# A change to a kernel

A Trainium2 kernel in Tile. Each change is traced through the code before it is run; then its result is given, and at the end why.

## The inputs

From the reference program:

~~~python
D_MODEL = 1024
BATCH = 1
SEQ = 1024
DEPTH = 1
HEAD_DIM = 64
RWKV_HEADS = 8
RWKV_WIDTH = RWKV_HEADS * HEAD_DIM
ATT_HEADS = 8
ATT_WIDTH = ATT_HEADS * HEAD_DIM
IDX_HEADS = 8
IDX_DIM = 64
DECAY_RANK = 64
AAA_RANK = 64
GATE_RANK = 128
MAX_TOPK = 256
Q_BLOCK = 128
ROPE_THETA = 10000.0
D_FF = ((8 * D_MODEL // 3 + 255) // 256) * 256
NORM_EPS = 1e-6
LNX_EPS = 64e-5
RWKV_COLS = 3 * RWKV_WIDTH + DECAY_RANK + AAA_RANK + GATE_RANK
ATT_COLS = 3 * ATT_WIDTH
IDX_COLS = IDX_HEADS * IDX_DIM + IDX_DIM + IDX_HEADS
GATE_COLS = 2 * D_MODEL
IN_COLS = RWKV_COLS + ATT_COLS + IDX_COLS + GATE_COLS
kernel_name = "hybrid_rwkv7_dsa_gated_block"
_drawn_inputs = setup_inputs
def setup_inputs(seed: int = 0) -> dict:
    key = jax.random.key(seed)
    ks = jax.random.split(key, 24)
    nrm = lambda k, shape, s: jax.random.normal(k, shape, jnp.float32) * s
    return {
        "x": jax.random.normal(ks[0], (BATCH, SEQ, D_MODEL), jnp.float32),
        "norm1_g": 1.0 + nrm(ks[1], (D_MODEL,), 0.05),
        "w_in": nrm(ks[2], (D_MODEL, IN_COLS), D_MODEL ** -0.5),
        "tshift_mu": jax.random.uniform(ks[3], (RWKV_COLS,), jnp.float32),
        "w_decay_up": nrm(ks[4], (DECAY_RANK, RWKV_WIDTH), 0.5 * DECAY_RANK ** -0.5),
        "w0": nrm(ks[5], (RWKV_WIDTH,), 0.5),
        "a_up": nrm(ks[6], (AAA_RANK, RWKV_WIDTH), 0.5 * AAA_RANK ** -0.5),
        "a0": nrm(ks[7], (RWKV_WIDTH,), 0.5),
        "g_up": nrm(ks[8], (GATE_RANK, RWKV_WIDTH), GATE_RANK ** -0.5),
        "k_k": 0.85 + nrm(ks[9], (RWKV_WIDTH,), 0.05),
        "k_a": 1.0 + nrm(ks[10], (RWKV_WIDTH,), 0.05),
        "r_k": nrm(ks[11], (RWKV_HEADS, HEAD_DIM), 0.1),
        "lnx_g": 1.0 + nrm(ks[12], (RWKV_WIDTH,), 0.05),
        "lnx_b": nrm(ks[13], (RWKV_WIDTH,), 0.01),
        "w_o_rwkv": nrm(ks[14], (RWKV_WIDTH, D_MODEL), RWKV_WIDTH ** -0.5),
        "w_o_att": nrm(ks[15], (ATT_WIDTH, D_MODEL), ATT_WIDTH ** -0.5),
        "w_out": nrm(ks[16], (D_MODEL, D_MODEL), D_MODEL ** -0.5),
        "norm2_g": 1.0 + nrm(ks[17], (D_MODEL,), 0.05),
        "w_ffn_in": nrm(ks[18], (D_MODEL, 2 * D_FF), D_MODEL ** -0.5),
        "w_ffn_out": nrm(ks[19], (D_FF, D_MODEL), D_FF ** -0.5),
        "normf_g": 1.0 + nrm(ks[20], (D_MODEL,), 0.05),
    }
def setup_inputs(seed=0):
    import zlib
    import numpy as np
    out = dict(_drawn_inputs(seed))
    spreads = {}
    factors = {'w_decay_up': 2.862, 'k_k': 50.771, 'k_a': 2.728, 'lnx_g': 3.531, 'lnx_b': 25.071}
    for name, (base, spread) in spreads.items():
        noise = np.random.default_rng([zlib.crc32(name.encode()), seed]).standard_normal(out[name].shape)
        drawn = base * np.exp(spread * noise) if base else spread * noise
        out[name] = __import__('jax').numpy.asarray(drawn.astype(out[name].dtype))
    for name, factor in factors.items():
        out[name] = (out[name] * factor).astype(out[name].dtype)
    return out
~~~

## The kernel

This version passes the check below. Parts that the changes do not touch are left out, as marked.

~~~python
import math
from collections import deque
from contextlib import ExitStack, nullcontext
import numpy as np
import concourse.bass as bass
import concourse.tile as tile
from concourse import mybir
from concourse._compat import with_exitstack
F32 = mybir.dt.float32
F32R = mybir.dt.float32r
BF16 = mybir.dt.bfloat16
I32 = mybir.dt.int32
I16 = mybir.dt.int16
U16 = mybir.dt.uint16
I8 = mybir.dt.int8
AF = mybir.ActivationFunctionType
ALU = mybir.AluOpType
AX = mybir.AxisListType
D = 1024
S = 1024
HT = 512
NFF = 22
GROUPS = [(0, 8), (8, 8), (16, 6)]
TOPK = 256
C1 = math.exp(-0.5)
NEG = -3.0e38
BIG = 1.0e30
CT_R, CT_K, CT_V, CT_WA, CT_GD = 0, 4, 8, 12, 13
CT_Q, CT_AK, CT_AV = 14, 18, 22
CT_IQ, CT_IK = 26, 30
CT_GA, CT_GB = 31, 39
NCT = 47
P_N1, P_N2, P_NF, P_MU, P_W0, P_A0, P_KK, P_KA, P_LG, P_LB, P_RK = 0, 8, 16, 24, 38, 42, 46, 50, 54, 58, 62
NPAR = 66
K_ID, K_ONE, K_CAUS = range(3)
@with_exitstack
def block_kernel(ctx: ExitStack, tc: tile.TileContext, ins: dict, outT: bass.AP, outR: bass.AP, stop=None, dbg=None):
    nc = tc.nc
    V, A, G, T, SY = nc.vector, nc.scalar, nc.gpsimd, nc.tensor, nc.sync
    cp = ctx.enter_context(tc.tile_pool(name="cp", bufs=1))
    wp = ctx.enter_context(tc.tile_pool(name="wp", bufs=2))
    tp = ctx.enter_context(tc.tile_pool(name="tp", bufs=4))
    dp = ctx.enter_context(tc.tile_pool(name="dp", bufs=1, space=bass.MemoryType.DRAM))
    psA = ctx.enter_context(tc.tile_pool(name="psA", bufs=3, space=bass.MemoryType.PSUM))
    psM = ctx.enter_context(tc.tile_pool(name="psM", bufs=5, space=bass.MemoryType.PSUM))
    par = cp.tile([128, NPAR], F32, name="par")
    omu = cp.tile([128, 14], F32, name="omu")
    rsk = cp.tile([128, 2, 4], F32, name="rsk")
    kc = cp.tile([128, 2, 128], F32, name="kc")
    state = cp.tile([128, 4, 64], F32, tag="S", name="S", bufs=2)
    G.dma_start(kc, ins["consts"][:, 0:2, :])
    ident, ones = kc[:, K_ID, :], kc[:, K_ONE, :]
    A.dma_start(par, ins["params"])
    V.tensor_scalar(omu, par[:, P_MU:P_MU + 14], -1.0, 1.0, op0=ALU.mult, op1=ALU.add)
    hb = cp.tile([128, 16], F32, name="hb")
    V.tensor_scalar(hb[:, 0:8], par[:, P_W0:P_W0 + 8], 0.5, None, op0=ALU.mult)
    V.tensor_scalar(hb[:, 8:12], par[:, P_KA:P_KA + 4], 0.5, None, op0=ALU.mult)
    V.tensor_scalar(hb[:, 12:16], par[:, P_KA:P_KA + 4], -0.5, 1.0, op0=ALU.mult, op1=ALU.add)
    mhalf = cp.tile([128, 16], F32, name="mhalf")
    V.memset(mhalf, -0.5)
    widx = cp.tile([128, 8, 8], F32, name="widx")
    halo = cp.tile([128, 14], F32, name="halo")
    smp = ctx.enter_context(tc.tile_pool(name="smp", bufs=1, side="right"))
    smp.tile([128, 48], F32, name="edge")
    def scratch(name, shape):
        return [dp.tile(shape, F32, name=f"{name}{h}") for h in range(2)]
    d_rw = {ct: dp.tile([n, 128, S], F32, name=f"d_rw{ct}")
# ... lines 68 to 77 left out
    d_s = dp.tile([4, 2, HT], F32, name="d_s")
    d_bs = [dp.tile([2, 4, 256], F32, name=f"d_bs{q}") for q in range(4)]
    d_n = [dp.tile([64, 32, 32], F32, name=f"d_n{q}") for q in range(4)]
    d_w = [dp.tile([64, 32, 32], F32, name=f"d_w{q}") for q in range(4)]
    def acc():
        return psA.tile([128, HT], F32, tag="acc", name="acc")
    def mix():
        return psM.tile([128, HT], F32, tag="mix", name="mix")
    def tmp():
        return tp.tile([128, HT], F32, tag="tmp", name="tmp")
    def split(hi, lo, x):
        A.activation(hi, x, AF.Copy)
        V.tensor_tensor(lo, x, hi.bitcast(F32), op=ALU.subtract)
    wq = [SY]
    def raw_weights(src, nk=8):
        st = wp.tile([128, nk, 128], F32, tag="wst", name="wst", bufs=3)
        wq[0].dma_start(st, src)
        return st
    def weights(src, nk=8, rush=True, st=None, pool=None):
        with tc.high_priority() if rush else nullcontext():
            if st is None:
                st = raw_weights(src, nk)
            hi, lo = ((pool or wp).tile([128, nk, 128], F32R, tag=tag, name=tag, bufs=8 if pool else None)
                      for tag in ("whi", "wlo"))
            split(hi, lo, st)
        return hi, lo
    def mm3(ps, w, act, nk=8, wk=0, ak=0, tok=None):
        whi, wlo = w
        ahi, alo = act
        tok = slice(0, HT) if tok is None else tok
        for k in range(nk):
            T.matmul(ps, whi[:, wk + k, :], ahi[:, ak + k, tok], start=k == 0, stop=False)
            T.matmul(ps, whi[:, wk + k, :], alo[:, ak + k, tok], start=False, stop=False)
            if k % 2:
                yield 4
        for k in range(nk):
            T.matmul(ps, wlo[:, wk + k, :], ahi[:, ak + k, tok], start=False, stop=k == nk - 1)
            if k % 4 == 3 or k == nk - 1:
                yield k % 4 + 1
    def mm3_last(pss, ws, act, nk, tok=slice(0, HT), within=False):
        ahi, alo = act
        def terms(i, ks, js=range(3)):
            ps, (whi, wlo) = pss[i], ws[i]
            for j in js:
                w, a = ((whi, ahi), (wlo, ahi), (whi, alo))[j]
                for k in ks:
                    T.matmul(ps, w[:, k, :], a[:, k, tok], start=k == 0 and j == 0, stop=k == nk - 1 and j == 2)
                yield len(ks)
# ... lines 126 to 135 left out
    fill = deque()
    credit = [0]
    def pump(n):
        credit[0] += n
        while credit[0] > 0 and fill:
            try:
                credit[0] -= abs(next(fill[0]))
            except StopIteration:
                fill.popleft()
        if not fill:
            credit[0] = 0
    beside = [None]
    def ticks(n, m):
        for i in range(m):
            pump(n * (i + 1) // m - n * i // m)
            next(beside[0], None)
    def run(*gens):
        for g in gens:
            for _ in g:
                pass
    def run_over(gen):
        for n in gen:
            if n < 0:
                pump(-n)
# ... lines 160 to 176 left out
    def act_tiles(pool, tag, tags=None):
        hi, lo = ((tags or (f"{tag}hi", f"{tag}lo"))[i] for i in range(2))
        return (pool.tile([128, 8, HT], F32R, tag=hi, name=f"{tag}hi"),
                pool.tile([128, 8, HT], F32R, tag=lo, name=f"{tag}lo"))
    def opened(side, name, **kw):
        stack = ExitStack()
        return stack, stack.enter_context(tc.tile_pool(name=name, bufs=1, side=side, reuse_waits="tile", **kw))
    class Rms:
        def __init__(self, h, tok=slice(0, HT)):
            self.h, self.tok, self.n = h, tok, (tok.stop - tok.start) // 128
            self.acc = tp.tile([128, HT], F32, tag="sacc", name="sacc", bufs=2)
        def add(self, k):
            n = 128 * self.n
            if k == 0:
                A.activation(self.acc[:, :n], self.h[:, 0, self.tok], AF.Square)
            else:
                sq = tmp()
                A.activation(sq[:, :n], self.h[:, k, self.tok], AF.Square)
                V.tensor_tensor(self.acc[:, :n], self.acc[:, :n], sq[:, :n], op=ALU.add)
        def columns(self, rs2=None):
            ss, n = mix(), self.n
            for t in range(n):
                T.matmul(ss[:, 2 * t:2 * t + 2], self.acc[:, t * 128:(t + 1) * 128], ones[:, 0:2],
                         start=True, stop=True)
            rs = cp.tile([128, 4], F32, tag="rs", name="rs", bufs=1)
            V.tensor_scalar(rs[:, :n], ss[:, 0:2 * n:2], 1.0 / D, 1e-6, op0=ALU.mult, op1=ALU.add)
            if rs2 is None:
                rs2 = cp.tile([128, 4], F32, tag="rs2", name="rs2", bufs=1)
            G.tensor_tensor(rs2[:, :n], rs[:, :n], mhalf[:, :n], op=ALU.pow)
            self.rs2 = rs2
        def spread(self):
            rb = mix()
            for t in range(self.n):
                T.matmul(rb[:, t * 128:(t + 1) * 128], self.rs2[:, t:t + 1].to_broadcast([128, 128]), ident,
                         start=True, stop=True)
            return rb[:, :128 * self.n]
        def row(self):
            rb = self.spread()
            row = tp.tile([128, HT], F32, tag="sacc", name="row", bufs=2)
            A.activation(row, rb, AF.Copy)
            return row
    def gsplit(hi, lo, x, gcol):
        g = par[:, gcol:gcol + 1]
        A.activation(hi, x, AF.Copy, scale=g)
        V.scalar_tensor_tensor(lo, x, g, hi.bitcast(F32), op0=ALU.mult, op1=ALU.subtract)
    def load_x(half, h, js):
        src = ins["xT"][:, half * HT:(half + 1) * HT].rearrange("(k p) t -> p k t", p=128)
        for j in js:
            SY.dma_start(h[:, j, :], src[:, j, :])
    rows = [None, None]
    def proj(ct, us, out, off=0):
        w = weights(ins["w_in"][ct])
        for half, u in enumerate(us):
            ps = acc()
            o = off if half == 0 else 0
            yield from mm3(ps[:, :HT - o], w, u, tok=slice(o, HT))
            out(half, ps)
    def stage(pool, dt=F32):
        return pool.tile([128, 2, HT], dt, tag="stg", name="stg", bufs=2)
    def shifted(st, half, ct, x):
        mu = par[:, P_MU + ct:P_MU + ct + 1]
        s, y = st[:, half, :], tmp()
        V.tensor_tensor(y, x, rows[half], op=ALU.mult)
        A.activation(s, y, AF.Copy, scale=omu[:, ct:ct + 1])
        V.scalar_tensor_tensor(s[:, 1:], y[:, :HT - 1], mu, s[:, 1:], op0=ALU.mult, op1=ALU.add)
        if half == 0:
            V.tensor_copy(halo[:, ct:ct + 1], y[:, HT - 1:HT])
        else:
            V.scalar_tensor_tensor(s[:, 0:1], halo[:, ct:ct + 1], mu, s[:, 0:1], op0=ALU.mult, op1=ALU.add)
    def swapped(x):
        return x.rearrange("p (n s t) -> p n s t", s=2, t=64)
    def proj_rwkv(us, pj, groups):
        for g0, n in groups:
            for j in range(n):
                st = stage(pj)
                yield from proj(g0 + j, us, lambda half, ps: shifted(st, half, g0 + j, ps))
                if g0 in (CT_R, CT_K, CT_V) and j % 2:
                    d, t = (swapped(x) for x in (d_rw[g0][j], st.rearrange("p h t -> p (h t)")))
                    for i in range(2):
                        SY.dma_start(d[:, :, i, :], t[:, :, 1 - i, :])
                else:
                    SY.dma_start(d_rw[g0][j], st.rearrange("p h t -> p (h t)"))
    def rope_a(cs, ps, half, off=0, scale=1.0):
        n, t0 = HT - off, half * HT + off
        ab = tmp(), tmp()
        for i in range(2):
            V.scalar_tensor_tensor(ab[i][:, :n], ps[:, :n], scale, cs[:, i, t0:t0 + n], op0=ALU.mult, op1=ALU.mult)
        return ab
    def rope_b(cs, ps, ab, pj, dst, half, off=0, scale=1.0):
        n, t0 = HT - off, half * HT + off
        for i, op in ((1, ALU.subtract), (0, ALU.add)):
            u, d = tmp(), ab[1 - i]
            V.scalar_tensor_tensor(u[:, :n], ps[:, :n], scale, cs[:, i, t0:t0 + n], op0=ALU.mult, op1=ALU.mult)
            V.tensor_tensor(d[:, :n], d[:, :n], u[:, :n], op=op)
            st = stage(pj, F32R)
            split(st[:, 0, :n], st[:, 1, :n], d[:, :n])
            for rows_, d in dst:
                SY.dma_start(d[:, :, :, off:].rearrange("i h (p s) t -> s (h p) i t", s=2)[1 - i],
                             st[rows_, :, :n].bitcast(F32))
    def proj_rope(ct, us, pj, cs, dst, scale=1.0, off=0, acc=acc):
        wa, wb = weights(ins["w_in"][ct]), weights(ins["w_in"][ct + 1])
        for half, u in enumerate(us):
            o = off if half == 0 else 0
            ps = acc()
            yield from mm3(ps[:, :HT - o], wa, u, tok=slice(o, HT))
            ab = rope_a(cs, ps, half, o, scale)
            ps = acc()
            yield from mm3(ps[:, :HT - o], wb, u, tok=slice(o, HT))
            rope_b(cs, ps, ab, pj, dst(half), half, o, scale)
    def rope_one(cs, x, half):
        c = slice(half * HT, (half + 1) * HT)
        dst, s = tmp(), tmp()
        A.activation(s[0:32, :], x[32:64, :], AF.Copy, scale=-1.0)
        A.activation(s[32:64, :], x[0:32, :], AF.Copy)
        V.tensor_tensor(dst[0:64, :], x[0:64, :], cs[0:64, 0, c], op=ALU.mult)
        V.tensor_tensor(s[0:64, :], s[0:64, :], cs[0:64, 1, c], op=ALU.mult)
        V.tensor_tensor(dst[0:64, :], dst[0:64, :], s[0:64, :], op=ALU.add)
        return dst
    def first(us, xp, pj, cp2, cs):
        hs = [xp[half].tile([128, 8, HT], F32, tag=f"h{half}", name="h") for half in range(2)]
# ... lines 297 to 303 left out
        ws = [tuple(wp.tile([128, 8, 128], F32R, tag=tag, name=tag) for tag in ("whi", "wlo")) for _ in range(2)]
        sqs, raws = [], []
        for half, h in enumerate(hs):
# ... lines 307 to 328 left out
            raw = cp2.tile([128, HT], F32, tag=f"raw{half}", name="raw")
            A.activation(raw, pss[0], AF.Copy)
            wa = cp2.tile([128, HT], F32, tag=f"wa{half}", name="wa")
            A.activation(wa, pss[1], AF.Copy)
            raws.append((raw, wa))
        def scale(half):
            rows[half] = sqs[half].row()
            for i in range(2):
                c = cs[:, i, half * HT:(half + 1) * HT]
                V.tensor_tensor(c, c, rows[half], op=ALU.mult)
        def shift():
            st = stage(pj)
            for half in range(2):
                shifted(st, half, CT_WA, raws[half][1])
            SY.dma_start(d_rw[CT_WA][0], st.rearrange("p h t -> p (h t)"))
        def rest():
            for half in range(2):
                ik = rope_one(cs, raws[half][0], half)
                kst = stage(pj, F32R)
                split(kst[0:64, 0, :], kst[0:64, 1, :], ik[0:64, :])
                for i in range(2):
                    SY.dma_start(d_ik[half].rearrange("c (p s) t -> s p c t", s=2)[i],
                                 kst[32 * i:32 * i + 32, :, :].bitcast(F32))
# ... lines 352 to 361 left out
        for half, o in enumerate((off, 0)):
# ... lines 363 to 369 left out
        for half in range(2):
# ... lines 371 to 378 left out
    def proj_v(us, pj):
        def flip(raw, half, j):
            pt = mix()
            for t in range(4):
                T.transpose(pt[:, t * 128:(t + 1) * 128], raw[:, t * 128:(t + 1) * 128], ident)
            st = stage(pj)
            for t in range(4):
                A.activation(st[:, 0, t * 128:(t + 1) * 128], pt[:, t * 128:(t + 1) * 128], AF.Copy,
                             scale=rsk[:, half, t:t + 1])
            SY.dma_start(d_v[half][:, :, j * 128:(j + 1) * 128].rearrange("t p c -> p t c"),
                         st[:, 0, :].rearrange("p (t c) -> p t c", t=4))
        prev = []
        for j in range(4):
            def out(half, ps):
                if len(prev) > 1:
                    flip(*prev.pop(0))
                raw = tmp()
                A.activation(raw, ps, AF.Copy)
                prev.append((raw, half, j))
# ... lines 398 to 402 left out
    def proj_qk(us, pj, cs):
        for g, bank in enumerate((acc, mix)):
            yield from proj_rope(CT_AK + 2 * g, us, pj, cs, lambda half: [
                (slice(64 * a, 64 * a + 64), d_k[half][2 * g + a].rearrange("(i e) p t -> i e p t", i=2))
                for a in range(2)], acc=bank)
            yield from proj_rope(CT_Q + 2 * g, us, pj, cs, lambda half: [
                (slice(0, 128), d_q[half][:, 4 * g:4 * g + 4])], scale=0.125, acc=bank)
    def proj_gates(half, u, tiles):
        for g in tiles:
            def out(_, ps):
                t = tmp()
                V.tensor_tensor(t, ps, rows[half], op=ALU.mult)
                A.activation(t, t, AF.Tanh, scale=0.5)
                A.dma_start(d_g[half][g], t)
            yield from proj(CT_GA + g, [u], out)
    V.memset(state, 0.0)
    sref = [state]
    def rwkv_consts(p):
        ind = p.tile([128, 128], F32, name="ind")[:, 0:32]
        SY.dma_start(ind, ins["ind"])
        wup = p.tile([128, 512], F32, name="wup")
        SY.dma_start(wup, ins["wa_up"])
        gup = p.tile([128, 512], F32, name="gup")
        SY.dma_start(gup, ins["g_up"])
        rmask = p.tile([128, 256], F32, name="rmask")
        SY.dma_start(rmask, ins["rmask"])
        ind16 = p.tile([16, 512], F32R, name="ind16")
# ... lines 430 to 432 left out
        for tag, n in [("wa", 256), ("gd", 256), ("x0", 1024), ("x7", 1024), ("v", 1024), ("x1", 1024), ("x2", 1024),
                       ("x4", 1024), ("x5", 1024), ("x3", 1024), ("AR", 2048), ("rhs", 512), ("UV0", 1024),
                       ("UV1", 1024), ("BK0", 1024), ("BK1", 1024), ("x6", 1024)]:
            p.tile([128, n], F32, tag=tag, name=tag)
        cmask = p.tile([128, 192], F32, name="cmask")
        SY.dma_start(cmask, ins["cmask"])
        p.tile([128, 64], F32, name="edge")
        return cmask, wup, gup, rmask, ind, ind16
    def rwkv(half, p, consts, ready=None):
        cmask, wup, gup, rmask, ind, ind16 = consts
        def t4(tag, shape=(128, 4, 256)):
            return p.tile(list(shape), F32, tag=tag, name=tag)
        for q in range(2 * half, 2 * half + 2):
            c0 = q % 2 * 256
            def load(tag, ct, n):
                t = p.tile([128, n, 256], F32, tag=tag, name=tag)
                (G if q == 0 else SY).dma_start(t, d_rw[ct][:, :, q * 256:(q + 1) * 256].rearrange("c p t -> p c t"))
                return t
# ... lines 451 to 479 left out
            P = p.tile([128, 4, 4, 65], F32, tag="P", name="P")
# ... lines 481 to 485 left out
            PC = p.tile([128, 4, 4], F32, tag="PC", name="PC")
# ... lines 487 to 489 left out
            def sums(x):
                ps = mix()
                for ct in range(4):
                    T.matmul(ps[32 * ct:32 * ct + 32, 0:256], ind, x[:, ct, :], start=True, stop=True)
                return ps[:, 0:256]
            km = t4("x5")
            kk = t4("x3")
            AR = p.tile([128, 4, 4, 2, 64], F32, tag="AR", name="AR")
# ... lines 498 to 505 left out
            nq = p.tile([128, 2, 128], F32, tag="rhs", name="nq")
# ... lines 507 to 514 left out
            nr = p.tile([128, 16], F32, tag="nr", name="nr")
# ... lines 516 to 518 left out
            nr2 = p.tile([128, 2, 2, 8], F32, tag="tw", name="nr2")
# ... lines 520 to 526 left out
            nrT = p.tile([16, 256], F32R, tag="rhs", name="nrT")
# ... lines 528 to 537 left out
            UV = [p.tile([128, 2, 512], F32, tag=f"UV{i}", name="UV") for i in range(2)]
# ... lines 539 to 551 left out
            BK = [p.tile([128, 2, 2, 4, 64], F32, tag=f"BK{c}", name="BK") for c in range(2)]
# ... lines 553 to 565 left out
            bs = p.tile([128, 256], F32, tag="wa", name="bs")
# ... lines 567 to 571 left out
            MT = []
            for c in range(4):
                pr, pa = divmod(c, 2)
                m = p.tile([128, 8, 128], F32, tag=f"x{c}", name="MT")
# ... lines 576 to 593 left out
            NAT = []
            for pr in range(2):
                n = p.tile([128, 2, 512], F32, tag=f"x{4 + pr}", name="NAT")
# ... lines 597 to 604 left out
            N = p.tile([128, 32, 32], F32, tag="x6", name="N")
            for par_ in range(2):
                SY.dma_start(N[64 * par_:64 * par_ + 64], d_n[q])
            W = p.tile([128, 16, 32], F32, tag="x7", name="W")
# ... lines 609 to 611 left out
            tw = p.tile([128, 160], F32, tag="tw", name="tw")
# ... lines 613 to 620 left out
            TT = p.tile([128, 2, 8, 64], F32, tag="BK0", name="TT")
            TZ = p.tile([128, 2, 2, 8, 32], F32, tag="BK1", name="TZ")
# ... lines 623 to 649 left out
            def inner(pr):
                ps = mix()
                for h, pa, ba, kb in both:
                    hc = hd[h][3]
                    T.matmul(ps[ba:ba + 64, hc], MT[2 * pr + pa][kb:kb + 64, h, ba:ba + 64],
                             UV[pr][kb:kb + 64, pa, hc], start=True, stop=True)
                rhs = p.tile([128, 512], F32, tag="rhs", name="rhs")
                A.activation(rhs, ps, AF.Copy)
                return rhs
# ... lines 659 to 691 left out
            for pr in range(2):
                yb = p.tile([128, 2, 512], F32, tag=("P", "x6")[pr], name="yb")
                yc, y2 = yb[:, 0, :], yb[:, 1, :]
                for pa in range(2):
# ... lines 696 to 703 left out
                    def tiles(x, y):
                        return y.rearrange("p (c t) -> p c t", c=4)[:, x::2, :]
# ... lines 706 to 731 left out
                    new = cp.tile([128, 4, 64], F32, tag="S", name="S", bufs=2)
# ... lines 733 to 744 left out
                mn = p.tile([128, 8], F32, tag="mn", name="mn", bufs=2)
# ... lines 746 to 751 left out
                vr = p.tile([128, 8], F32, tag="vr", name="vr", bufs=2)
                V.tensor_reduce(vr, y2.rearrange("p (h t) -> p h t", h=8), axis=AX.X, op=ALU.add)
                V.tensor_scalar(vr, vr, 1.0 / 64, 64e-5, op0=ALU.mult, op1=ALU.add)
                rs = p.tile([128, 8], F32, tag="yrs", name="yrs", bufs=2)
# ... lines 756 to 763 left out
    def pieces(n):
        m = -(-n // 512)
        return [(i * (n // m), n // m) for i in range(m)]
    blocks_of = [range(4 * h, 4 * h + 4) for h in range(2)]
    LATE = [7, 6]
    def masks(bp, p):
        caus = p.tile([128, 128], F32, name="caus")
        bias, kept = {}, {}
        for b in range(8):
            n = (b + 1) * 128
            if b in LATE:
                kept[b] = bp.tile([128, n], F32, name=f"kept{b}")
                bias[b] = kept[b].bitcast(BF16)[:, 0:n]
            else:
                bias[b] = bp.tile([128, n], BF16, name=f"bias{b}")
            if b < 2:
                V.memset(bias[b], 0.0)
        bp.tile([128, 16], F32, name="edge")
        return caus, bias, kept
    def scores(keep, p, caus, kept):
        SY.dma_start(caus, ins["consts"][:, K_CAUS, :])
        ik = p.tile([128, 2, S], F32R, name="ik")
# ... lines 786 to 790 left out
        for b in range(2, 8):
            n = (b + 1) * 128
            iq = p.tile([128, 8, 128], F32R, tag="iq", name="iq", bufs=2)
# ... lines 794 to 797 left out
            s = kept[b] if b in kept else keep.tile([128, n], F32, tag=f"sc{b}", name="sc")
            for c, w in pieces(n):
                for h in range(8):
# ... lines 801 to 803 left out
                    rl = p.tile([128, 512], F32, tag="rl", name="rl", bufs=3)
# ... lines 805 to 816 left out
    def image(s, t):
        si = s.bitcast(I32)
        V.tensor_scalar(t, si, 31, 0x7fffffff, op0=ALU.arith_shift_right, op1=ALU.bitwise_and)
        V.tensor_tensor(si, si, t, op=ALU.bitwise_xor)
    def select(p, xs, order, nv, bias, junk, junka, scratch):
        nb = len(order)
        def small(tag):
            return p.tile([128, nb], F32, tag=f"{tag}{nb}", name=tag)
# ... lines 825 to 853 left out
        V.tensor_tensor(top, z, sgn, op=ALU.mult)
# ... lines 855 to 863 left out
        V.tensor_scalar(z, sgn, 32767.5, None, op0=ALU.mult)
        yield 1
        yield from search(xs)
        low, neg = top, ge
        V.tensor_tensor(low, z, sgn, op=ALU.mult)
# ... lines 869 to 883 left out
    def attend(half, p, bias):
        blocks, nk = blocks_of[half], (half + 1) * HT
        def load(hp, behind=None):
            eng = G
            k = p.tile([128, 2, 2, nk], F32R, tag="k", name="k", bufs=2)
# ... lines 889 to 895 left out
            v = p.tile([128, nk // 128, 128], F32, tag="v", name="v", bufs=2)
# ... lines 897 to 900 left out
        def load_q(hp, part):
            q = p.tile([128, 2, 256], F32R, tag="q", name="q", bufs=2 + 2 * half)
            for i in range(2):
                G.dma_start(q[64 * i:64 * i + 64, :, :].bitcast(F32),
                            d_q[half][i, 2 * hp:2 * hp + 2, :, part * 256:part * 256 + 256].rearrange("g p t -> p g t"))
            kqv[hp][1].append(q)
        def logits(hp, bi, e, kqv, sm):
# ... lines 908 to 910 left out
            L = p.tile([128, nk], F32, tag="L", name="L", bufs=4)
            mx = smp.tile([128, 2], F32, tag="mx", name="mx", bufs=4)
# ... lines 913 to 923 left out
        def turn(bi, L):
            b, pts = blocks[bi], []
            for c in range(0, b + 1, 4):
                w = min(4, b + 1 - c)
                ps = mix()
                for j in range(w):
                    T.transpose(ps[:, j * 128:(j + 1) * 128], L[:, (c + j) * 128:(c + j + 1) * 128], ident)
                pt = p.tile([128, 4, 128], F32, tag="pt", name="pt", bufs=4 + 4 * half)
                A.activation(pt[:, :w, :], ps[:, :w * 128].rearrange("p (j t) -> p j t", j=w), AF.Copy)
                pts.append(pt)
            return pts
        def values(bi, pts, kqv, py):
            b, v = blocks[bi], kqv[2]
            for j in range(b, -1, -1):
                for e in range(2):
                    T.matmul(py[64 * e:64 * e + 64, bi * 128:(bi + 1) * 128], v[:, j, 64 * e:64 * e + 64],
                             pts[e][j // 4][:, j % 4, :], start=j == b, stop=j == 0)
        def close1(sm):
            ri = smp.tile([128, 2, 4], F32, tag="ri", name="ri", bufs=2)
            V.reciprocal(ri.rearrange("p e b -> p b e"), sm)
            return ri
        def close2(ri, py, hp):
# ... lines 946 to 955 left out
            y = p.tile([128, HT], F32, tag="y", name="y")
# ... lines 957 to 961 left out
        def close3(x, hp):
            rb = tmp()
            for e in range(2):
                SY.dma_start(rb[64 * e:64 * e + 64, :], d_s[hp][e].partition_broadcast(64))
            return rb, x[1]
        def close4(x, hp):
            rb, y = x
            V.tensor_tensor(rb, y, rb, op=ALU.mult)
            SY.dma_start(d_yb[half][hp], rb)
        def close(closing):
            step, hp, x = closing.pop()
            if step == 2:
                closing.append((3 if half else 4, hp, close2(x, pys[hp], hp)))
            elif step == 3:
                closing.append((4, hp, close3(x, hp)))
            else:
                close4(x, hp)
# ... lines 979 to 981 left out
        for i in range(len(units) + 2):
            if i < len(units):
# ... lines 984 to 992 left out
                if bi == 0:
                    sms[hp] = smp.tile([128, 4, 2], F32, tag="sm", name="sm", bufs=3)
                Ls[i] = []
            for e in range(2):
                if i < len(units):
                    Ls[i].append(logits(hp, bi, e, kqv[hp], sms[hp]))
                    yield 5 if half else (bi + 3) // 2
                if 0 <= i - 1 < len(units):
                    ptss.setdefault(i - 1, []).append(turn(units[i - 1][1], Ls[i - 1][e]))
                    yield 4 if half else (units[i - 1][1] + 3) // 2
            if i >= 2:
                hp2, bi2 = units[i - 2]
                if bi2 == 0:
                    pys[hp2] = mix()
                values(bi2, ptss.pop(i - 2), kqv[hp2], pys[hp2])
                if bi2 == 3:
                    ri = close1(sms[hp2])
                yield 4 if half else bi2 + 1
                if bi2 == 3:
                    closing.append((2, hp2, ri))
                elif closing:
                    close(closing)
        while closing:
            yield -6
            close(closing)
    def merge(half, zp, zs):
        yt = yhi, ylo = act_tiles(zp, "y", ("s0", "s1"))
        mt = act_tiles(zp, "m", ("s2", "s3"))
        for j in range(8):
            t = ylo[:, j, :].bitcast(F32)
            SY.dma_start(t, (d_ya if j < 4 else d_yb)[half][j % 4])
            split(yhi[:, j, :], ylo[:, j, :], t)
        yield -30
        for d in range(8):
            w = weights(ins["w_o"][d])
            ga, gb = tmp(), tmp()
            SY.dma_start(ga, d_g[half][d])
            SY.dma_start(gb, d_g[half][8 + d])
            pa = acc()
            yield from mm3(pa, w, yt, nk=4)
            V.scalar_tensor_tensor(ga, ga, 1.0, pa, op0=ALU.add, op1=ALU.mult)
            pb = acc()
            yield from mm3(pb, w, yt, nk=4, wk=4, ak=4)
            V.scalar_tensor_tensor(gb, gb, 1.0, pb, op0=ALU.add, op1=ALU.mult)
            V.tensor_tensor(ga, ga, gb, op=ALU.add)
            A.activation(mt[0][:, d, :], ga, AF.Copy, scale=0.5)
            V.scalar_tensor_tensor(mt[1][:, d, :], ga, 0.5, mt[0][:, d, :].bitcast(F32), op0=ALU.mult,
                                   op1=ALU.subtract)
        yield -10
        h = zp.tile([128, 8, HT], F32, tag="s0", name="h")
        load_x(half, h, range(8))
        sq = Rms(h)
        zt = zhi, zlo = act_tiles(zp, "z", ("s1", "s3"))
        pss = []
        if half == 0:
            pss = [acc(), acc()]
            yield from mm3_last(pss, [weights(ins["w_out"][d]) for d in range(2)], mt, 8)
        for d in range(8):
            if d < len(pss):
                ps = pss[d]
            else:
                ps = acc()
                yield from mm3(ps, weights(ins["w_out"][d]), mt)
            V.tensor_tensor(h[:, d, :], h[:, d, :], ps, op=ALU.add)
            A.activation(zhi[:, d, :], h[:, d, :], AF.Copy, scale=par[:, P_N2 + d:P_N2 + d + 1])
            SY.dma_start(d_h[half][d], h[:, d, :])
            sq.add(d)
        for d in range(8):
            V.scalar_tensor_tensor(zlo[:, d, :], h[:, d, :], par[:, P_N2 + d:P_N2 + d + 1],
                                   zhi[:, d, :].bitcast(F32), op0=ALU.mult, op1=ALU.subtract)
        zs.extend((zt, sq))
    def mm3_late(pss, ws, act):
        ahi, alo = act
        for ks in (range(7), range(7, 8)):
            for ps, (whi, wlo) in zip(pss, ws):
                for w in (whi, wlo):
                    for k in ks:
                        T.matmul(ps, w[:, k, :], ahi[:, k, :], start=k == 0 and w is whi, stop=False)
                    yield len(ks)
        for ps, (whi, _) in zip(pss, ws):
            for k in range(8):
                T.matmul(ps, whi[:, k, :], alo[:, k, :], start=False, stop=k == 7)
            yield 8
    def ffn_in(f, zs, gi):
        z, sq = zs[:2]
        g0, gn = GROUPS[gi]
        for j in range(gn):
            pg, pu = acc(), acc()
            src = [ins["w_ffn_in"][2 * (g0 + j) + i] for i in range(2)]
            if gi == j == 0:
                ws = [weights(x) for x in src]
                first_ = mm3_late([pg, pu], ws, z)
                for i, n in enumerate(first_):
                    yield n
                    if i == 3:
                        sq.columns()
                zs.append(sq.row())
                yield 4
            else:
                yield from mm3(pg, weights(src[0]), z)
                yield from mm3(pu, weights(src[1]), z)
            row = zs[2]
            x, t = tmp(), tmp()
            V.tensor_tensor(x, pg, row, op=ALU.mult)
            A.activation(t, x, AF.Tanh, scale=0.5)
            V.scalar_tensor_tensor(t, t, 1.0, x, op0=ALU.add, op1=ALU.mult)
            V.scalar_tensor_tensor(x, pu, 0.5, row, op0=ALU.mult, op1=ALU.mult)
            V.tensor_tensor(t, t, x, op=ALU.mult)
            split(f[0][:, j, :], f[1][:, j, :], t)
    def ffn_out(half, zp, f, gi, sqs=None):
        gn = GROUPS[gi][1]
        final = sqs is not None
        if final:
            h = zp.tile([128, 8, HT], F32, tag="s1", name="h")
            sqs.append(Rms(h))
            for d in range(8):
                G.dma_start(h[:, d, :], d_h[half][d])
        def w(d):
            return weights(ins["w_fo1"][d] if final else ins["w_fo0"][gi, d], gn)
        pss = [acc() for _ in range(1 if final else 2)]
        yield from mm3_last(pss, [w(d) for d in range(len(pss))], f, gn, within=half == 1)
        for d in range(8):
            if final:
                t = h[:, d, :]
            else:
                t = tmp()
                SY.dma_start(t, d_h[half][d])
            if d < len(pss):
                ps = pss[d]
            else:
                ps = acc()
                yield from mm3(ps, w(d), f, nk=gn)
            V.tensor_tensor(t, t, ps, op=ALU.add)
            if final:
                sqs[0].add(d)
            else:
                SY.dma_start(d_h[half][d], t)
    def norm_out(half, sq, shared=(), stores=None):
        yield -18
        for k in shared:
            u = sq.h[:, k, sq.tok]
            A.activation(u, u, AF.Copy, scale=par[:, P_NF + k:P_NF + k + 1])
        sq.columns()
        yield -22
        rb = sq.spread()
        if shared:
            row = tmp()[:, :128 * sq.n]
            A.activation(row, rb, AF.Copy)
        for k in [*shared, *(k for k in range(8) if k not in shared)]:
            u = sq.h[:, k, sq.tok]
            if k in shared:
                G.tensor_tensor(u, u, row, op=ALU.mult)
            else:
                V.scalar_tensor_tensor(u, u, par[:, P_NF + k:P_NF + k + 1], rb, op0=ALU.mult, op1=ALU.mult)
            dst = outT[k * 128:(k + 1) * 128, half * HT + sq.tok.start:half * HT + sq.tok.stop]
            if k in shared:
                stores.append((dst, u))
            else:
                SY.dma_start(dst, u)
    def finish_out(half, zp, f):
        gn, n = GROUPS[-1][1], HT - 128
        tok, last = slice(0, n), slice(n, HT)
        h = zp.tile([128, 8, HT], F32, tag="s1", name="h")
        for d in range(8):
            G.dma_start(h[:, d, :], d_h[half][d])
        with tc.tile_pool(name="wf", bufs=1, side="left", reuse_waits="tile") as wf:
            whi, wlo = (wf.tile([128, 8, gn, 128], F32R, name=f"wf{i}") for i in range(2))
            hT, out = (wf.tile([128, D], F32, name=x) for x in ("hT", "oT"))
            grow = wf.tile([128, D], F32, name="grow")
            ss = wf.tile([128, 128], F32, name="ssT")
            G.dma_start(grow, ins["normf"].partition_broadcast(128))
            def w(d):
                with tc.high_priority():
                    split(whi[:, d], wlo[:, d], raw_weights(ins["w_fo1"][d], gn))
                return whi[:, d], wlo[:, d]
# ... lines 1168 to 1184 left out
            stores = []
            before = norm_out(half, sq, (5, 6, 7), stores)
            next(before)
            for g, (c, m) in enumerate(((0, 4), (4, 2), (6, 2))):
                cols = slice(c * 128, (c + m) * 128)
                ps = acc()[:, :m * 128]
                for k in range(gn):
                    for a, b in ((f[0], whi), (f[1], whi), (f[0], wlo)):
                        T.matmul(ps, a[:, k, last], b[:, c:c + m, k, :], start=k == 0 and a is f[0] and b is whi,
                                 stop=k == gn - 1 and b is wlo)
                    if g == 2 and k == 0:
                        for i in range(m):
                            T.matmul(ps[:, i * 128:(i + 1) * 128], h[:, c + i, last], ident, start=False, stop=False)
                    if (g, k) in ((0, 2), (1, 3)):
                        next(before, None)
                x, sum_ = tmp()[:, :m * 128], ss[:, g:g + 1]
                if g < 2:
                    with tc.high_priority():
# ... lines 1203 to 1207 left out
            squared = A.activation(x, ps, AF.Square, accum_out=sum_)
            with tc.issue_after(squared.ins):
                for d, u in stores:
                    A.dma_start(d, u)
# ... lines 1212 to 1218 left out
            SY.dma_start(outR[:, 512:1024], out[:, 512:1024])
    def ffn(half, zp, zs, kept):
        for gi in range(len(GROUPS)):
            f = act_tiles(zp, "f", ("s2", "s0"))
            yield from ffn_in(f, zs, gi)
            if gi < len(GROUPS) - 1:
                yield from ffn_out(half, zp, f, gi)
        kept.append(f)
    def chain(*gens):
        for g in gens:
            yield from g
    ctx.enter_context(tc.manual_schedule(engines={mybir.EngineType.PE}))
    su, us = [], []
    for half in (1, 0):
        st, up = opened("left", f"up{half}")
        su.append(st)
        us.insert(0, act_tiles(up, f"u{half}"))
    sb, bp = opened("right", "bp")
    sc_, cp2 = opened("right", "cs")
    caus, bias, kept = masks(bp, cp2)
    cs = cp2.tile([128, 2, S], F32, name="cs")
    sx = [opened("right", f"xp{half}") for half in range(2)]
    spj, pj = opened("left", "pj")
    run(proj_iq(us, pj, cs, proj_rwkv(us, pj, [(CT_GD, 1)]), *first(us, [p for _, p in sx], pj, cp2, cs)))
    for st, _ in reversed(sx):
        st.close()
    ss, sp = opened("right", "se")
    ss1, sp1 = opened("right", "se1")
    fill.append(chain(proj_rwkv(us, pj, [(CT_K, 4), (CT_R, 4), (CT_V, 4)]), proj_qk(us, pj, cs)))
    pump(64)
    scs = scores(sp, sp1, caus, kept)
    ss1.close()
    junkl = bp.tile([128, S], I8, name="junkl")
    with tc.tile_pool(name="se2", bufs=1, side="right", reuse_waits="tile") as sp2:
        order = [5, 2, 4, 3]
        for b in order + LATE:
            image(scs[b], sp2.tile([128, (b + 1) * 128], I32, tag="im", name="im", bufs=2))
            pump(10)
        junk = [sp2.tile([128, S], BF16, tag=f"junk{i}", name="junk") for i in range(2)]
        for y in select(sp2, [scs[b] for b in order], order, 2, bias, *junk,
                        lambda n: sp2.tile([128, S], BF16, tag="mk", name="mk", bufs=4)[:, :n]):
            pump((17, 18, 22)[y])
    run(*fill)
    fill.clear()
    fill.append(proj_v(us, pj))
    beside[0] = select(bp, [kept[b] for b in LATE], LATE, 0, bias, None, junkl,
                  lambda n: tmp().bitcast(BF16)[:, :n])
    fill.append(proj_gates(0, us[0], range(16)))
    ss.close()
    sc_.close()
    wq[0] = A
    sr, rp = opened("right", "rw")
    consts = rwkv_consts(rp)
    at0 = []
    def att0():
        spj.close()
        su.pop().close()
        at0.append(opened("right", "at0"))
        gates = proj_gates(1, us[1], range(16))
        for _ in range(16):
            yield next(gates)
        yield from blend(attend(0, at0[0][1], bias), gates, 2, 2)
    fill.append(att0())
    rwkv(0, rp, consts)
    zps, z0, f0 = [], [], []
    def ready():
        run(*fill)
        fill.clear()
        at0[0][0].close()
        su.pop().close()
        zps.append(opened("left", "zp0"))
        m = merge(0, zps[0][1], z0)
        next(m)
        fill.append(chain(m, ffn(0, zps[0][1], z0, f0)))
    rwkv(1, rp, consts, ready)
    wq[0] = SY
    sz0, zp0 = zps[0]
    sr.close()
    with tc.tile_pool(name="at1", bufs=1, side="right", reuse_waits="tile") as ap:
        pump(130)
        for n in attend(1, ap, bias):
            pump(abs(n))
        run(*fill)
        fill.clear()
    sb.close()
    (sz1, zp1), z1, f1, sq0 = opened("right", "zp1"), [], [], []
    fill.append(ffn_out(0, zp0, f0[0], 2, sq0))
    run_over(merge(1, zp1, z1))
    run(*fill)
    fill.append(ffn(1, zp1, z1, f1))
    pump(100)
    run_over(norm_out(0, sq0[0]))
    run(*fill)
    sz0.close()
    finish_out(1, zp1, f1[0])
    sz1.close()
def _consts():
    i = np.arange(128)
    p, f = i[:, None], i[None, :]
    k = np.zeros((128, 3, 128), np.float32)
    k[:, K_ID] = p == f
    k[:, K_ONE] = 1.0
    k[:, K_CAUS] = np.where(f <= p, 0.0, NEG)
    return k
def _rope():
    inv = (np.float32(1.0) / np.power(np.float32(10000.0), np.arange(32, dtype=np.float32) * np.float32(2.0)
                                      / np.float32(64.0))).astype(np.float32)
    ang = (np.arange(S, dtype=np.float32)[:, None] * inv[None, :]).astype(np.float32).astype(np.float64)
    r = np.zeros((128, 2, S), np.float32)
    r[:, 0] = np.tile(np.cos(ang).T, (4, 1))
    r[:, 1] = np.tile(np.sin(ang).T, (4, 1))
    return r
def _layout(x, norm1_g, w_in, tshift_mu, w_decay_up, w0, a_up, a0, g_up, k_k, k_a, r_k,
            lnx_g, lnx_b, w_o_rwkv, w_o_att, w_out, norm2_g, w_ffn_in, w_ffn_out, normf_g):
    def cols(w):
        k, c = w.shape
        return np.ascontiguousarray(w.reshape(k // 128, 128, c // 128, 128).transpose(2, 1, 0, 3))
    def vec(v):
        return v.reshape(-1, 128).T
# ... lines 1338 to 1340 left out
    def halves(w):
        return w.reshape(D, 2, 4, 2, 32).transpose(0, 1, 3, 2, 4).reshape(D, 512)
# ... lines 1343 to 1357 left out
    a["rmask"] = np.tile((np.arange(256) % 64 != 0).astype(np.float32), (128, 1))
# ... lines 1359 to 1368 left out
def kernel(**inputs):
# ... lines 1370 to 1373 left out
    ins = {k: nc.dram_tensor(f"in_{k}", v.shape, mybir.dt.from_np(v.dtype), kind="ExternalInput").ap()
           for k, v in arrays.items()}
    outs = [nc.dram_tensor(n, s, F32, kind="ExternalOutput").ap()
# ... lines 1377 to 1383 left out
~~~

## The check

Each version is built for the chip and then run in the instruction-level simulator with its race detector on. The run must end, and the outputs must be finite and agree with the reference within bounds. A version can fail by a data race, a semaphore race, a deadlock, NaN or inf, wrong values, a read of memory that it has not written, or a refusal by the build. The simulator fills memory that was never written with NaN and refuses most reads of bytes that still belong to an earlier tile. Tile gives a tile its slot at its first write; tiles of one tag take their slots in the order in which the code first writes them, while other ready work may be reordered; a deadlock over slots is found when the kernel is built.

## Change 1, to the kernel above

~~~diff
--- before.py
+++ after.py
@@ -21,6 +21,8 @@
 HT = 512
 NFF = 22
 GROUPS = [(0, 8), (8, 8), (16, 6)]
+BLOCKED = range(3, 20)
+HB = HT // 2
 TOPK = 256
 C1 = math.exp(-0.5)
 NEG = -3.0e38
@@ -1042,7 +1044,7 @@
         h = zp.tile([128, 8, HT], F32, tag="s0", name="h")
         load_x(half, h, range(8))
         sq = Rms(h)
-        zt = zhi, zlo = act_tiles(zp, "z", ("s1", "s3"))
+        zt = zhi, zlo = act_tiles(zp, "z", ("s1", "s3")) if half == 0 else (None, None)
         pss = []
         if half == 0:
             pss = [acc(), acc()]
@@ -1054,9 +1056,13 @@
                 ps = acc()
                 yield from mm3(ps, weights(ins["w_out"][d]), mt)
             V.tensor_tensor(h[:, d, :], h[:, d, :], ps, op=ALU.add)
-            A.activation(zhi[:, d, :], h[:, d, :], AF.Copy, scale=par[:, P_N2 + d:P_N2 + d + 1])
+            if half == 0:
+                A.activation(zhi[:, d, :], h[:, d, :], AF.Copy, scale=par[:, P_N2 + d:P_N2 + d + 1])
             SY.dma_start(d_h[half][d], h[:, d, :])
             sq.add(d)
+        if half == 1:
+            zs.append(sq)
+            return
         for d in range(8):
             V.scalar_tensor_tensor(zlo[:, d, :], h[:, d, :], par[:, P_N2 + d:P_N2 + d + 1],
                                    zhi[:, d, :].bitcast(F32), op0=ALU.mult, op1=ALU.subtract)
@@ -1224,6 +1230,150 @@
             if gi < len(GROUPS) - 1:
                 yield from ffn_out(half, zp, f, gi)
         kept.append(f)
+    def operands(zp, op, sq, row):
+        h = sq.h
+        z = zhi, zlo = act_tiles(zp, "z", ("s1", "s3"))
+        b = {(r, c): h[:, 4 * r:4 * r + 4, HB * c:HB * c + HB] for r in range(2) for c in range(2)}
+        ts = {i: tuple(op.tile([128, 4, HB], F32R, name=f"t{i}{n}") for n in ("hi", "lo")) for i in range(1, 5)}
+        def steps():
+            for k in range(8):
+                V.scalar_tensor_tensor(h[:, k, :], h[:, k, :], par[:, P_N2 + k:P_N2 + k + 1], row,
+                                       op0=ALU.mult, op1=ALU.mult)
+                split(zhi[:, k, :], zlo[:, k, :], h[:, k, :])
+                yield
+            x, y = b[0, 0], b[0, 1]
+            V.tensor_tensor(x, x, y, op=ALU.subtract)
+            split(*ts[1], x)
+            yield
+            V.tensor_tensor(y, b[1, 1], y, op=ALU.subtract)
+            for i, o in ((2, b[1, 1]), (4, b[1, 0])):
+                V.scalar_tensor_tensor(x, x, -1.0, o, op0=ALU.mult, op1=ALU.subtract)
+                split(*ts[i], x)
+                yield
+            split(*ts[3], y)
+            yield
+        return z, ts, steps()
+    def ffn_blocked(zp, z, ts, steps, wr, kept):
+        zb = {(r, c): tuple(x[:, 4 * r:4 * r + 4, HB * c:HB * c + HB] for x in z) for r in range(2) for c in range(2)}
+        def prepare(J, out):
+            hi, lo = (wr[0].tile([128, 5, 4, 128], F32R, tag=f"b{n}", name=f"b{n}", bufs=2) for n in ("hi", "lo"))
+            raw = wr[0].tile([128, 4, 4, 128], F32, tag="raw", name="raw", bufs=2)
+            def steps():
+                g, u = (raw_weights(ins["w_ffn_in"][2 * J + i]) for i in range(2))
+                for i, a, b in ((0, u[:, 0:4], u[:, 4:8]), (3, g[:, 0:4], u[:, 0:4])):
+                    V.tensor_tensor(raw[:, i], a, b, op=ALU.add)
+                    yield
+                V.tensor_tensor(raw[:, 1], raw[:, 0], g[:, 0:4], op=ALU.add)
+                V.tensor_tensor(raw[:, 2], raw[:, 1], g[:, 4:8], op=ALU.add)
+                yield
+                for i in (0, 2):
+                    split(hi[:, i:i + 2], lo[:, i:i + 2], raw[:, i:i + 2])
+                    yield
+                gs = weights(None, st=g, rush=False)
+                yield
+                split(hi[:, 4], lo[:, 4], u[:, 4:8])
+                w = [tuple(x[:, 4 * i:4 * i + 4] for x in gs) for i in range(2)]
+                out.extend(w + [(hi[:, i], lo[:, i]) for i in range(5)])
+                while True:
+                    yield
+            return steps()
+        def product(ps, w, a, opens=False):
+            (whi, wlo), (ahi, alo) = w, a
+            for k in range(4):
+                T.matmul(ps, whi[:, k, :], ahi[:, k, :], start=opens and k == 0, stop=False, skip_group_check=True)
+                T.matmul(ps, whi[:, k, :], alo[:, k, :], start=False, stop=False, skip_group_check=True)
+            for k in range(4):
+                T.matmul(ps, wlo[:, k, :], ahi[:, k, :], start=False, stop=k == 3, skip_group_check=True)
+        ready, nxt, prev = {}, [iter(())], []
+        def other(J):
+            if J in BLOCKED:
+                ready[J] = []
+                nxt[0] = prepare(J, ready[J])
+            else:
+                nxt[0] = iter(())
+        def last_block():
+            x, w, m5, t, j, f = prev.pop()
+            product(x, w, ts[4])
+            V.scalar_tensor_tensor(t[:, :HB], x, -0.5, t[:, :HB], op0=ALU.mult, op1=ALU.mult)
+            V.scalar_tensor_tensor(t[:, HB:], m5, -0.5, t[:, HB:], op0=ALU.mult, op1=ALU.mult)
+            split(f[0][:, j, :], f[1][:, j, :], t)
+        def pair(J, j, f, ends):
+            a11, a12, s1, s2, s4, s3, a22 = ready.pop(J)
+            x, y, p = mix()[:, :HB], acc()[:, :HB], mix()[:, :HB]
+            c, m5 = tmp(), wr[1].tile([128, HB], F32, tag="m5", name="m5", bufs=2)
+            product(x, a11, zb[0, 0], True)
+            A.activation(c[:, :HB], x, AF.Copy)
+            next(nxt[0], None)
+            yield 6
+            product(y, s1, ts[1], True)
+            A.activation(m5, y, AF.Copy)
+            next(nxt[0], None)
+            yield 6
+            product(p, a12, zb[1, 0], True)
+            V.tensor_tensor(c[:, :HB], c[:, :HB], p, op=ALU.add)
+            next(nxt[0], None)
+            yield 6
+            product(x, s2, ts[2])
+            A.activation(c[:, HB:], x, AF.Copy)
+            next(nxt[0], None)
+            yield 6
+            if prev:
+                last_block()
+                yield 6
+            t = tmp()
+            def low():
+                product(y, s4, zb[1, 1])
+                V.tensor_tensor(c[:, HB:], c[:, HB:], y, op=ALU.add)
+                A.activation(t, c, AF.Tanh, scale=0.5)
+                V.scalar_tensor_tensor(t, t, 1.0, c, op0=ALU.add, op1=ALU.mult)
+                next(nxt[0], None)
+            def high():
+                product(x, s3, ts[3])
+                V.tensor_tensor(m5, x, m5, op=ALU.add)
+                next(nxt[0], None)
+            for step in ((high, low) if ends else (low, high)):
+                step()
+                yield 6
+            for _ in range(2):
+                next(nxt[0], None)
+            prev.append((x, a22, m5, t, j, f))
+            if ends:
+                last_block()
+                yield 6
+        for gi, (g0, gn) in enumerate(GROUPS):
+            f = act_tiles(zp, "f", ("s2", "s0"))
+            for j in range(gn):
+                J = g0 + j
+                if J in BLOCKED:
+                    other(J + 1 if j < gn - 1 else -1)
+                    yield from pair(J, j, f, j == gn - 1 or J + 1 not in BLOCKED)
+                    continue
+                if J + 1 in BLOCKED:
+                    other(J + 1)
+                pss = [acc(), acc()]
+                for i, ps in enumerate(pss):
+                    for n in mm3(ps, weights(ins["w_ffn_in"][2 * J + i]), z):
+                        yield n
+                    for _ in range(4):
+                        next(nxt[0], None)
+                    next(steps, None)
+                t = tmp()
+                A.activation(t, pss[0], AF.Tanh, scale=0.5)
+                V.scalar_tensor_tensor(t, t, 1.0, pss[0], op0=ALU.add, op1=ALU.mult)
+                V.scalar_tensor_tensor(t, pss[1], 0.5, t, op0=ALU.mult, op1=ALU.mult)
+                split(f[0][:, j, :], f[1][:, j, :], t)
+            if gi < len(GROUPS) - 1:
+                done, left = 0, 24 * gn
+                for n in ffn_out(1, zp, f, gi):
+                    yield n
+                    if done < left - 48 <= done + n:
+                        other(g0 + gn)
+                    elif done >= left - 48:
+                        next(nxt[0], None)
+                    done += n
+                for _ in range(8):
+                    next(nxt[0], None)
+        kept.append(f)
     def chain(*gens):
         for g in gens:
             yield from g
@@ -1303,14 +1453,28 @@
     sb.close()
     (sz1, zp1), z1, f1, sq0 = opened("right", "zp1"), [], [], []
     fill.append(ffn_out(0, zp0, f0[0], 2, sq0))
+    sop, op = opened("right", "op")
     run_over(merge(1, zp1, z1))
+    pump(14)
+    z1[0].columns()
+    pump(14)
+    row = z1[0].row()
+    pump(4)
+    z, ts, steps = operands(zp1, op, z1[0], row)
+    for _ in range(8):
+        next(steps)
+        pump(9)
     run(*fill)
-    fill.append(ffn(1, zp1, z1, f1))
-    pump(100)
+    wr = [None, op]
+    fill.append(ffn_blocked(zp1, z, ts, steps, wr, f1))
+    pump(50)
     run_over(norm_out(0, sq0[0]))
+    sz0.close()
+    sw, wr[0] = opened("left", "wr")
     run(*fill)
-    sz0.close()
+    sw.close()
     finish_out(1, zp1, f1[0])
+    sop.close()
     sz1.close()
 def _consts():
     i = np.arange(128)
~~~

### Trace

1. The hunks, in order.
 - Constants: `BLOCKED = range(3, 20)`, `HB = 256`.
 - `merge`: half 1 makes no z, appends only `sq` and returns; half 0 is unchanged.
 - `operands`: scales `h` (tag s0) in place, writes z (s1, s3) and eight `ts` tiles in pool `op`.
 - `ffn_blocked`: tags bhi, blo, raw in `wr[0]`, m5 in `op`; wst, whi, wlo; PSUM tags mix and acc; tmp; f (s2, s0).
 - Driver: `op` opened on the right above zp1, `wr` on the left after `sz0.close()`, new pump counts, and `sop.close()` before `sz1.close()`.

2. Algebra, weights. Take A = [g; -u], so A11=g0, A12=g1, A21=-u0, A22=-u1. `raw[0]`=u0+u1=-S1. `raw[1]`=raw0+g0=-(S1-A11)=-S2. `raw[2]`=raw1+g1=A12-S2=S4. `raw[3]`=g0+u0=A11-A21=S3. `out` holds g0, g1, then items 0 to 4, and `pair` unpacks `a11, a12, s1, s2, s4, s3, a22`. The order matches.

3. Algebra, activations. x=B11-B12=-T1 goes to `ts[1]`. Then y=B22-B12=T3. x=-x-B22=T1-B22=-T2 goes to `ts[2]`, and x=-x-B21=T2-B21=T4 to `ts[4]`. `ts[3]` is T3. x reads y's old value before y changes, and b[1,1] and b[1,0] are never overwritten.

4. Products. x=P1, copied to c. y=P5, copied to m5. p=P2, so c low = P1+P2 = C11. x adds (-S2)(-T2), giving U2, copied to c high. y adds S4·B22, so c high = U2+P5+P3 = C12. x adds S3·T3, giving U3, and m5 = U3+P5 = C22. `last_block` adds u1·T4 = -P4, so x = C21. C21 and C22 are minus the up projection, and both are multiplied by -0.5 against t = 2·silu. The signs close.

5. PSUM. Could resuming with `start=False` after `stop` lose the sum? The Trainium skill's PSUM page says that the stop flag has no effect and bits stay set until the next first-flag matmul on that bank. x, y and p are different whole-bank tiles, and only the opening product of each sets `start`. Reads between products are ordered with the next writes by Tile. x(J-1), x(J) and p(J) need three of five mix slots; y needs one of three acc slots.

6. Does `prepare` finish? Its steps: loads and raw0; raw3; raw1 and raw2; split 0:2; split 2:4; gs; final split with `out.extend`. That makes 7. `pair` calls next four times, then twice in low and high, then twice more: 8. J=2 gives 2×4=8. At a group's end, `left`=192 and the threshold is 144. If `mm3_last` yields 48 for two outputs (partly left out), `other(8)` fires when d=5 ends, and d=6 and d=7 give 12 calls, plus 8. J=15 to 16 is the same. J=19 has `ends` true and an empty `nxt`. Every `ready.pop(J)` finds seven entries.

7. Is `wr[0]` ever used while None? `prepare(3)` is first called at J=2, after 96 units. Earlier pumping is 50, then 18 and 22 from `norm_out`: 90, with carried credit at most 0. Yields of 4 stop at 92 at most. `wr` is opened after that, so the access is safe.

8. Weight slots. wst has three: g(8), u(8) and w(6) fill them, and w(7) reuses w(6)'s. During J=2, g(3) and u(3) take two and J=2's up weights take the third. whi/wlo: gs(J+1) takes the slot that gs(J) does not hold; gs(J)'s products precede it on PE. No cycle.

9. bhi/blo. hi(J+1) is first written at call 4 of `pair(J)`, while hi(J-1) is still read by `last_block` emitted just after. The split must wait for those matmuls. They need x(J-1), `ts[4]` and a22, all produced earlier, so even ACT in code order makes progress. Raw has two slots and its reads end within its own preparation. m5(J+1) is written after the last read of m5(J-1).

10. h against f. f's low tile uses tag s0, which holds h. Steps 1 to 8 are run before `ffn_blocked`; J=0 runs steps 9 and 10, and J=1 runs 11 and 12. Yet J=0's `split(f[0][:, j, :], f[1][:, j, :], t)` comes in the code before steps 11 and 12, which still use h. Is this a slot deadlock? The low write gets its slot only after h's release, which follows all of h's accessors. Steps 11 and 12 need only h and fresh `op` tiles; neither needs f, a tmp or a later matmul. VectorE is not in the manual schedule (`engines={mybir.EngineType.PE}`), so ready work may pass the stalled subtract. PE needs f only in `ffn_out`. The stalled t keeps one of four tmp slots and J=1 needs one. With reordering this closes; in strict code order on VectorE it would be a cycle. This is the remaining risk.

11. sacc has two slots: sq0's acc and z1's acc. `row` takes z1's after `columns` has read it, and ends at step 8. rs2 is read by `row()` before `norm_out(0)` rewrites it. `pump(14)` between them runs no `columns`.

12. Residual. `SY.dma_start(d_h[half][d], h[:, d, :])` is emitted before h is scaled in place, and Tile orders that write behind the DMA's read. `ffn_out` then reads the unscaled residual. z = h·gain·row, so unblocked tiles correctly drop their row factor.

13. Space is near the limit, so it is summed in bytes per partition.
 - cp 3968; wp 12288+8192+8192=28672; tp 8192+4096=12288; smp's visible tiles 192+128+64+96=480. Base 45408.
 - zp0 and zp1: 131072. op: 8×4096+2×1024=34816.
 - Total 211296 against about 208 KiB (about 212,800), leaving about 1,500. Unseen cp or smp tiles would have to exceed that.
 - With wr (2×2×10240+2×8192=57344) the total is 203104. With wf (61952 visible) it is 207712.

 Pools close last-opened first on each side.

14. Operands. Every VectorE instruction reads at most one PSUM tensor: `t, t, 1.0, pss[0]`, `c, c, p`, `m5, x, m5`. F32R tiles are written by the engines through `split`. `hi[:, i:i+2]` has three free dimensions, 2×4×128, contiguous. Moving width is 256. `wr`'s bytes reuse zp0's after `norm_out` has issued its stores, with pool reuse waits.

15. Accuracy. One Winograd level adds a few rounded additions, each sum then split in hi and lo with three product terms. The growth is small beside the bounds expected, and top-k selection lies before this code.

16. Weighing. No wrong value or unwritten read was found. The riskiest access is the write of f's low tile while h has later readers; it closes because steps 11 and 12 are independent and VectorE may reorder. Next is the margin of about 1,500 bytes. The forecast is a pass.

Verdict before the run: it passes the check (chance of passing: 77 in 100).

### Result

The version passed the check. It also gave the right result on a Trainium2 chip.

## Why change 1 passed

A near version deadlocked:

~~~text
DeadlockException: Deadlock detected!
Tile whi_13961 (needed by I-13963, InstActivation from kernel.py::91) is waiting for a slot of tag 'whi' (without tag= or offset=, a tile's tag is its name) of pool 'wp' (bufs=2); all of that tag's slots are held by whi_13880, whi_13955.
Tile wst_14094 (needed by I-14095, InstDMACopy from kernel.py::96) is waiting for a slot of tag 'wst' (without tag= or offset=, a tile's tag is its name) of pool 'wp' (bufs=3); all of that tag's slots are held by wst_13959, wst_14024, wst_14059.
[cut]
~~~

From that version to this one (the hunks that bear on the fault; 3 others are left out):

~~~diff
--- before.py
+++ after.py
@@ -1346,5 +1346,5 @@
                 J = g0 + j
                 if J in BLOCKED:
-                    other(J + 1)
+                    other(J + 1 if j < gn - 1 else -1)
                     yield from pair(J, j, f, j == gn - 1 or J + 1 not in BLOCKED)
                     continue
@@ -1364,5 +1364,14 @@
                 split(f[0][:, j, :], f[1][:, j, :], t)
             if gi < len(GROUPS) - 1:
-                yield from ffn_out(1, zp, f, gi)
+                done, left = 0, 24 * gn
+                for n in ffn_out(1, zp, f, gi):
+                    yield n
+                    if done < left - 48 <= done + n:
+                        other(g0 + gn)
+                    elif done >= left - 48:
+                        next(nxt[0], None)
+                    done += n
+                for _ in range(8):
+                    next(nxt[0], None)
         kept.append(f)
     def chain(*gens):
~~~

The tightest place is the group boundary. `wp` has two slots of `whi`, and `ffn_out` starts with `[w(d) for d in range(len(pss))]`, two weight sets that `mm3_last` takes together. A set prepared for the next group's first blocked tile is read only after `ffn_out`.

The near version called `other(J + 1)` in a group's last pair as well. Its `gs` kept one `whi` slot through `ffn_out`, so w(0) took the other and w(1) found none. The message fits: `whi_13961` waits while `whi_13880` and `whi_13955` hold both slots. Likely these are w(1), the early `gs` and w(0); the message does not name their roles. The `wst` wait then follows, since raw weights cannot be split.

Two edits prevent this. `other(J + 1 if j < gn - 1 else -1)` prepares nothing in the last pair. The loop around `ffn_out` calls `other(g0 + gn)` only when 48 of 192 units remain, and `gs` is the sixth of 12 calls, after w(6)'s matmuls; w(7) then reuses w(6)'s slot. Eight further calls finish anything left.

The deciding rule comes from the message and the code: a tile waits until one of its tag's `bufs` slots is released, and PE keeps code order under `manual_schedule`.

The trace in hindsight. Step 6 counted seven preparation steps against eight calls per pair and 12 plus 8 at a boundary, and step 8 followed `wst` through w(6) and w(7), but `whi` only from one pair to the next. Together they show that late preparation can finish and that its raw weights fit. They did not count `whi` at the boundary, or say what `-1` prevents: an early `gs` beside the paired w(0) and w(1). Step 16 instead ranked f's low tile against `h` as the riskiest access.

The pass settles the build doubts of steps 10 and 13: that slot wait forms no cycle, and the pools fit, with a margin of about 1,500 bytes. It also settles step 15's guess on accuracy for the tested inputs. Step 6 rested on `mm3_last`, partly left out, for its 48 units. The correct chip result is separate evidence from the simulator's pass.

To carry over. When a change prepares weights ahead across a phase boundary, count the slots of each shared tag at the next phase's opening, especially where it takes two sets at once, and check that the early set's reader does not come after that phase.
